# A change to a kernel

A Trainium2 kernel in raw Bass. Each change is traced through the code before it is run; then its result is given, and at the end why.

## The inputs

From the reference program:

~~~python
D_MODEL = 1024
BATCH = 1
SEQ = 256
DEPTH = 2
PLE_DIM = 256
N_NORMS = 6
EPS = 1e-6
D_RNN = 1024
N_RNN_BLOCKS = 16
RNN_BLOCK = D_RNN // N_RNN_BLOCKS
CONV_WIDTH = 4
LRU_C = 8.0
N_DIFF_HEADS = 8
DIFF_HEAD_DIM = 64
DIFF_V_DIM = 2 * DIFF_HEAD_DIM
D_QK = N_DIFF_HEADS * 2 * DIFF_HEAD_DIM
D_ATTN = N_DIFF_HEADS * DIFF_V_DIM
ROPE_THETA = 10000.0
Q_BLOCK = 128
D_FF = 3584
N_EXPERTS = 8
TOP_K = 2
N_DENSE_LAYERS = (DEPTH + 1) // 2
N_MOE_LAYERS = DEPTH // 2
D_IN = 2 * D_RNN + 2 * D_QK + D_ATTN + 2 * D_MODEL
SPLIT_POINTS = (D_RNN, 2 * D_RNN, 2 * D_RNN + D_QK, 2 * D_RNN + 2 * D_QK,
                2 * D_RNN + 2 * D_QK + D_ATTN, 2 * D_RNN + 2 * D_QK + D_ATTN + D_MODEL)
kernel_name = 'hybrid_rglru_diffattn_moe_block'
~~~

The reference program's inputs, by name, type and shape:

~~~text
x: float32 [1, 256, 1024]
p: float32 [2, 1, 256, 256]
positions: int32 [1, 256]
norm_g: float32 [2, 6, 1024]
w_in: float32 [2, 1024, 7168]
conv_w: float32 [2, 4, 1024]
conv_b: float32 [2, 1024]
lru_wa: float32 [2, 16, 64, 64]
lru_ba: float32 [2, 1024]
lru_wx: float32 [2, 16, 64, 64]
lru_bx: float32 [2, 1024]
lru_lam: float32 [2, 1024]
diff_lambda: float32 [2, 4, 64]
subln_g: float32 [2, 128]
w_proj_a: float32 [2, 1024, 1024]
w_proj_b: float32 [2, 1024, 1024]
w_out: float32 [2, 1024, 1024]
ffn_w_gate: float32 [1, 1024, 3584]
ffn_w_up: float32 [1, 1024, 3584]
ffn_w_down: float32 [1, 3584, 1024]
router_w: float32 [1, 1024, 8]
moe_w_gate: float32 [1, 8, 1024, 3584]
moe_w_up: float32 [1, 8, 1024, 3584]
moe_w_down: float32 [1, 8, 3584, 1024]
ple_w_proj: float32 [2, 256, 1024]
ple_w_gate: float32 [2, 1024, 1024]
~~~

## The kernel

This version passes the check below. Parts that the changes do not touch are left out, as marked.

~~~python
import math
from contextlib import ExitStack
import numpy as np
import concourse.bass as bass
from concourse import mybir
ALU = mybir.AluOpType
ACT = mybir.ActivationFunctionType
AX = mybir.AxisListType
F32 = mybir.dt.float32
F32R = mybir.dt.float32r
I32 = mybir.dt.int32
P = 128
D = 1024
SEQ = 256
DEPTH = 2
KT = D // P
BLK = SEQ // P
# ... lines 18 to 20 left out
EPS = 1e-6
# ... lines 22 to 56 left out
def bass_hybrid_rglru_diffattn_moe(nc, x, p, positions, norm_g, w_in, conv_w, conv_b, lru_wa, lru_ba, lru_wx,
# ... lines 58 to 61 left out
    with ctx:
# ... lines 63 to 66 left out
        def keep(name, shape, dt=F32):
            off = cursor[0]
            size = 4 * int(np.prod(shape[1:]))
            cursor[0] = off + (size + 31) // 32 * 32
            return at(name, off, shape, dt)
        raw = [keep(f"raw{i}", [P, CH]) for i in range(RAW)]
        first = cursor[0]
        whi = [keep(f"whi{i}", [P, CH], F32R) for i in range(SPL)]
        wlo = [keep(f"wlo{i}", [P, CH], F32R) for i in range(SPL)]
        X = keep("X", [P, BLK, D])
        PF = keep("PF", [P, DEPTH, PKT, SEQ])
        IDENT = keep("IDENT", [P, P])
        SGN = keep("SGN", [P, 1])
        ONES = keep("ONES", [P, P])
        BEFORE = keep("BEFORE", [P, P])
        IOTA = keep("IOTA", [P, P])
        MASK = keep("MASK", [P, SEQ])
        COS = keep("COS", [P, SEQ])
        SIN = keep("SIN", [P, SEQ])
        V1 = keep("V1", [P, 98])
        V2 = keep("V2", [P, P])
        SPLAM = keep("SPLAM", [P, DEPTH * KT])
        GSUB = keep("GSUB", [P, DEPTH])
# ... lines 90 to 95 stand in the diff
        JUNK = keep("JUNK", [P, 1])
        SM = keep("SM", [P, 144])
        RT = keep("RT", [P, 14, BLK, EXPERTS])
        AMX = keep("AMX", [P, 2, 4])
        ASUM = keep("ASUM", [P, 2, 4])
        AR = keep("AR", [P, 2, 4])
        JR = keep("JR", [P, BLK, MAX_JOBS + 1])
        JINFO = keep("JINFO", [P, 5], I32)
        def beside(off, phase):
            return off + (first + phase - off) % LANE
        arena = beside(cursor[0], MOVING)
        KB = 1024
        end = 229344
        a0 = arena
        HH = at("HH", a0, [P, KT, SEQ], F32R)
        HL = at("HL", a0 + 8 * KB, [P, KT, SEQ], F32R)
# ... lines 112 to 132 left out
        V = at("V", o_q + 16 * KB, [P, BLK, D])
# ... lines 134 to 149 left out
        PP = (at("PP0", o_sga, [P, BLK, D]), at("PP1", o_q + 16 * KB, [P, BLK, D]))
        PHI = at("PHI", o_rt + 12 * KB, [P, PKT, SEQ], F32R)
        PLO = at("PLO", o_rt + 14 * KB, [P, PKT, SEQ], F32R)
        GROW = (at("GROW0", o_q, [P, D]), at("GROW1", a1 + 56 * KB, [P, D]), at("GROW2", o_q + 8 * KB, [P, D]),
                at("GROW3", o_q, [P, D]), at("GROW4", a0 + 12 * KB, [P, D]), at("GROW5", o_q + 8 * KB, [P, D]))
        ZG = (at("ZG0", o_q + 4 * KB, [P, D]), at("ZG1", a1 + 60 * KB, [P, D]), at("ZG2", o_q + 12 * KB, [P, D]),
              at("ZG3", o_q + 4 * KB, [P, D]), at("ZG4", a0 + 52 * KB, [P, D]), at("ZG5", o_q + 12 * KB, [P, D]))
        ZGB = {2: at("ZGB2", o_q + 16 * KB, [P, D]), 5: at("ZGB5", o_sga, [P, D])}
        SQR = (at("SQR0", o_q + 20 * KB, [P, 256]), at("SQR1", o_sga + 4 * KB, [P, 256]))
        Z = (at("Z0", o_q, [P, BLK, D]), at("Z1", a0 + 16 * KB, [P, BLK, D]))
        HF = at("HF", o_rt, [P, KT, SEQ])
        HROW = at("HROW", o_rt + 8 * KB, [P, D])
        HTOK = at("HTOK", o_gel, [P, BLK, D])
# ... lines 163 to 169 left out
        FACC = at("FACC", o_q, [P, BLK, D])
        FTWO = at("FTWO", a0, [P, BLK, D])
        XROW = at("XROW", a0 + 8 * KB, [P, D])
# ... lines 173 to 177 left out
        JT = at("JT", o_m + 3 * KB, [P, 2 + 2 * BLK, MAX_EXTRA, EXPERTS])
        MA = at("MA", o_q + 8 * KB, [P, 2, 512])
        Y = at("Y", o_m + 4 * KB, [P, D])
# ... lines 181 to 201 left out
        def ssz(b, h):
            return STAT[:, 2 * b + h:2 * b + h + 1]
        def ssx(b, h):
            return STAT[:, 4 + 2 * b + h:5 + 2 * b + h]
        def stat(i, b):
            return STAT[:, 8 + 2 * i + b:9 + 2 * i + b]
        BZ, DZ, RZ, BX, DX, RC = range(6)
        LAST = STAT[:, 20:21]
        h_rows = nc.dram_tensor("h_rows", (SEQ, D), F32, kind="Internal").ap()
        y_rows = nc.dram_tensor("y_rows", (SLOTS + 1, D), F32, kind="Internal").ap()
        lists = nc.dram_tensor("lists", (SLOTS + TOKENS, 2), F32, kind="Internal").ap()
        B = [ctx.enter_context(nc.psum_tensor(f"bank{i}", [P, 512], F32)) for i in range(8)]
        def sem(name):
            return ctx.enter_context(nc.semaphore(name))
        s_w = [sem(f"s_w{i}") for i in range(RAW)]
        s_hi = sem("s_hi")
        s_lo = sem("s_lo")
        s_pe = sem("s_pe")
        s_ld0 = sem("s_ld0")
        s_ld1 = sem("s_ld1")
        s_ld2 = sem("s_ld2")
# ... lines 223 to 228 stand in the diff
        s_dc = sem("s_dc")
        s_tq = sem("s_tq")
        s_tb = sem("s_tb")
        s_tc = sem("s_tc")
        s_g = sem("s_g")
        s_gh = sem("s_gh")
        s_r0 = sem("s_r0")
        s_r1 = sem("s_r1")
        s_c0 = sem("s_c0")
        s_c1 = sem("s_c1")
        s_c2 = sem("s_c2")
        s_eva = sem("s_eva")
        s_evd = sem("s_evd")
        s_u = sem("s_u")
        s_gt = sem("s_gt")
        s_ga = sem("s_ga")
# ... lines 245 to 249 left out
        s_rc = sem("s_rc")
# ... lines 251 to 277 left out
        s_zq = sem("s_zq")
        s_zd = sem("s_zd")
        s_zh = sem("s_zh")
        s_zb = sem("s_zb")
        s_zs = sem("s_zs")
        s_zp = sem("s_zp")
        s_xn = sem("s_xn")
        s_xq = sem("s_xq")
        s_xb = sem("s_xb")
        s_xs = sem("s_xs")
# ... lines 288 to 349 left out
        def by_halves(row):
            return row.rearrange("p (a n) -> p a n", a=2)
        def half(h):
            return slice(512 * h, 512 * h + 512)
        def order(n, b, h):
            return 2 * b + h + 1 if n in (1, 4) else 2 * h + b + 1
        def zcount(n, b, h):
            return 4 * n + order(n, b, h)
        def xcount(n, b, h):
            return 4 * n + 2 * b + h + 1
        def pcount(n, b, h):
            return {2: 0, 4: 5, 5: 9}[n] + order(n, b, h)
        def part(q):
            return slice(512 + 256 * q, 768 + 256 * q)
        def hcount(m, b, h):
            return 4 * (m if m < 4 else m - 1) + (2 * h + b + 1 if m in (0, 3) else 2 * b + h + 1)
# ... lines 366 to 371 stand in the diff
        T_BANK = (((4, 6), (5, 7)), ((2, 3), (2, 3)), ((2, 3), (2, 3)), ((6, 7), (2, 3)), ((2, 3), (2, 3)),
                  ((6, 7), (2, 3)))
        ROW_BANK = (7, 1)
        TURN_BANK = (3, 7)
        @block.sync
        def _(sp):
            def load(b, jobs, src, k):
                if isinstance(jobs, int) and b + FFN * jobs < RAW:
                    pass
                else:
                    sp.wait_ge(s_lo, 2 * (b - RAW + 1) + 2 * FFN * jobs)
                sp.dma_start(raw[b % RAW][:, :].rearrange("p (k n) -> p k n", k=k), src).then_inc(s_w[b % RAW], 16)
            def mixer(layer):
                b = BASE[layer]
                wi = rows(w_in[layer])
                for c in range(28):
# ... lines 388 to 394 left out
                    col = GROUP[c // 4] * D + (c % 4) * 256
# ... lines 396 to 446 left out
                    e = sp.value_load(JINFO[0:1, 1 + extra:2 + extra], min_val=0, max_val=EXPERTS - 1)
                    expert(EXPERTS + extra, e)
            quarters(MOE0, jobs, ple_w_gate[1])
            for blk in range(BLK):
                for h in range(2):
                    sp.wait_ge(s_xn, xcount(5, blk, h))
                    sp.dma_start(out[0, P * blk:P * blk + P, half(h)], X[:, blk, half(h)]).then_inc(s_out, 16)
            sp.wait_ge(s_out, 64)
        @block.gpsimd
        def _(pool):
            pool.memset(IDENT[:, :], 0.0).then_inc(s_pool, 1)
            pool.memset(SGN[:, :], 1.0).then_inc(s_sgn, 1)
            pool.memset(ONES[:, :], 1.0).then_inc(s_pool, 1)
            pool.memset(BEFORE[:, :], 1.0).then_inc(s_pool, 1)
            pool.memset(MASK[:, :], 0.0).then_inc(s_pool, 1)
# ... lines 462 to 467 stand in the diff
            pool.wait_ge(s_pool, 8)
            pool.affine_select(out=IDENT[:, :], in_=IDENT[:, :], compare_op=ALU.not_equal, fill=1.0, base=0,
                               pattern=[[-1, P]], channel_multiplier=1).then_inc(s_pool, 1)
            for n, (row, fill) in enumerate(((96, -1.0), (64, 1.0), (32, -1.0))):
                pool.wait_ge(s_sgn, n + 1)
                pool.affine_select(out=SGN[:, :], in_=SGN[:, :], compare_op=ALU.is_ge, fill=fill, base=-row,
                                   pattern=[[0, 1]], channel_multiplier=1).then_inc(s_sgn, 1)
            pool.affine_select(out=BEFORE[:, :], in_=BEFORE[:, :], compare_op=ALU.is_gt, fill=0.0, base=0,
                               pattern=[[1, P]], channel_multiplier=-1).then_inc(s_pool, 1)
            pool.affine_select(out=MASK[:, P:SEQ], in_=MASK[:, P:SEQ], compare_op=ALU.is_ge, fill=NEG, base=0,
                               pattern=[[-1, P]], channel_multiplier=1).then_inc(s_pool, 1)
            def gates(layer):
                for kind, w in enumerate((lru_wa, lru_wx)):
                    pairs = w[layer].rearrange("(t h) c d -> h c t d", h=2)
                    for h in range(2):
                        pool.dma_start(BD[HD * h:HD * h + HD, kind, :, HD * h:HD * h + HD], pairs[h]).then_inc(s_bd, 16)
            pool.wait_ge(s_bdz, 1)
            gates(0)
            def exchange(layer):
                for i in range(8):
                    n = 8 * layer + i
                    pool.wait_ge(s_eva, eva(layer, 4 + i))
                    if i < 4:
                        pool.wait_ge(s_u, 4 * layer + 4)
                    else:
                        pool.wait_ge(s_qr, n - 3)
                    for q in range(4):
# ... lines 495 to 504 stand in the diff
            gain_row(GROW[2], 0, 5, s_g)
            pool.wait_ge(s_pe, 2 * (GATE0 + 2))
            pool.memset(BD[:, :, :, :], 0.0).then_inc(s_bdz, 1)
# ... lines 508 to 513 stand in the diff
            gain_row(HROW, 1, 2, s_gh)
            pool.wait_ge(s_xn, xcount(3, 1, 1))
            pool.memset(NONE[:, :, :], 0.0).then_inc(m_no, 1)
            pool.memset(Y[:, :], 0.0).then_inc(m_no, 1)
            pool.iota(TW[:, :, :, 0], [[P, BLK], [0, 2]], base=0, channel_multiplier=1,
                      allow_small_or_imprecise_dtypes=True).then_inc(m_no, 1)
            pool.wait_ge(m_no, 3)
            pool.dma_start(lists.rearrange("(j s) w -> s j w", s=TOKENS), NONE[:, :, :]).then_inc(m_lz, 16)
            pool.dma_start(y_rows[TOKENS * (EXPERTS - 1):SLOTS, :].rearrange("(j s) d -> s j d", s=TOKENS),
                           Y[:, :].unsqueeze(1).to_broadcast([P, MAX_EXTRA + 1, D])).then_inc(m_yd, 16)
            pool.dma_start(y_rows[SLOTS:SLOTS + 1, :], Y[0:1, :]).then_inc(m_yd, 16)
            for b in range(BLK):
                pool.wait_ge(r_ht, 2 * b + 2)
                pool.dma_start(h_rows[P * b:P * b + P, :], HTOK[:, b, :]).then_inc(m_hd, 16)
            pool.wait_ge(m_lz, 16)
            pool.wait_ge(m_rows, 1)
# ... lines 530 to 567 left out
        def _(act):
            chain = [0]
            def link(ins):
                chain[0] += 1
                ins.then_inc(s_ac, 1)
                act.wait_ge(s_ac, chain[0])
# ... lines 574 to 602 left out
            def square_z(n, b, h):
                if n in (0, 3):
# ... lines 605 to 608 left out
                    square(B[Z_BANK[b][h]][:, :], ssz(b, h), s_zq)
                elif n == 1:
# ... lines 611 to 614 left out
                    square(B[Z_BANK[b][h]][:, :], ssz(b, h), s_zq)
                else:
                    act.wait_ge(s_zp, pcount(n, b, h))
                    src = FACC if n == 4 else Z[n // 3]
                    square(src[:, b, part(0) if n != 4 and (b, h) == (1, 1) else half(h)], ssz(b, h), s_zq)
            def root_z(n, b):
                act.wait_ge(s_zb, 2 * n + b + 1)
                halved = n in (2, 5) and b == 1
                if halved:
                    act.wait_ge(s_zd, n // 3 + 1)
                else:
                    act.wait_ge(s_zq, zcount(n, b, 1))
                nc.scalar.activation(stat(DZ, b), LAST[:, 0:1] if halved else ssz(b, 1), ACT.Sqrt, bias=stat(BZ, b),
                                     scale=1.0 / D).then_inc(s_zs, 1)
            def square_x(m, b):
                for h in range(2):
# ... lines 631 to 634 left out
                    square(X[:, b, half(h)], ssx(b, h), s_xq)
            def root_x(m, b):
                act.wait_ge(s_xb, 2 * m + b + 1)
                act.wait_ge(s_xq, 4 * m + 2 * b + 2)
                nc.scalar.activation(stat(DX, b), ssx(b, 1), ACT.Sqrt, bias=stat(BX, b),
                                     scale=1.0 / D).then_inc(s_xs, 1)
# ... lines 641 to 653 left out
            for b in range(BLK):
                root_x(0, b)
# ... lines 656 to 678 left out
            def table(f):
                if tables[0]:
                    act.wait_ge(s_tb, tables[0])
                tables[0] += 1
                nc.scalar.activation(JUNK[:, :], EPSC[:, :], f).then_inc(s_tb, 1)
# ... lines 684 to 687 left out
            def gate_functions(layer, j):
                for t in (2 * j, 2 * j + 1):
# ... lines 690 to 692 left out
                    link(nc.scalar.activation(T2[:, t, :], bank[:, 0:SEQ], ACT.Sigmoid, bias=V2[:, 80 + col:81 + col]))
                    nc.scalar.activation(IG[:, t, :], bank[:, SEQ:], ACT.Sigmoid, bias=V2[:, 96 + col:97 + col])
# ... lines 695 to 703 left out
            def mixer(layer):
                b = BASE[layer]
                for c in range(MIX - 4):
# ... lines 707 to 716 left out
                    elif 12 <= c < 16:
                        if c == 12:
                            act.wait_ge(s_rc, 6 * layer + 2)
                        for k in range(BLK):
                            ins = nc.scalar.activation(V[:, k, 256 * (c - 12):256 * (c - 11)],
                                                       B[c % 3][:, 256 * k:256 * k + 256], ACT.Copy,
                                                       scale=stat(RC, k))
# ... lines 724 to 732 left out
                    if c == 6:
                        act.wait_ge(s_ga, KT * (layer + 1))
                        act.wait_ge(s_iu, layer + 1)
                        nc.scalar.activation(SQ[:, :, :], TH[:, :, :], ACT.Sqrt).then_inc(s_sq, 1)
# ... lines 737 to 772 left out
                    if c == 25:
                        act.wait_ge(s_om, HEADS * (layer + 1))
                        nc.scalar.activation(HSD[:, :], B[3][:, 0:2 * HEADS], ACT.Sqrt, bias=EPSC[:, 0:1],
# ... lines 776 to 796 left out
            def gate_part(layer, jobs, q):
                if q == 0:
                    act.wait_ge(s_zh, layer + 1)
                else:
                    act.wait_ge(s_pe, 2 * ((MOE0 if layer else GATE0) + 4) + 2 * FFN * jobs)
                act.wait_ge(s_rc, 6 * layer + 6)
                nc.scalar.activation(Z[layer][:, 1, part(q)], B[PP_LAST[q]][:, 0:256], ACT.Sigmoid,
                                     scale=stat(RC, 1)).then_inc(s_pg, 1)
            def gate(layer, jobs, b, h):
                n = 3 * layer + 2
                if b == 0:
                    act.wait_ge(s_z, (10 if layer else 6) + h)
                else:
                    act.wait_ge(s_pe, 2 * ((MOE0 if layer else GATE0) + 2 * h + 2) + 2 * FFN * jobs)
                act.wait_ge(s_rc, 2 * n + b + 1)
                nc.scalar.activation(by_halves(Z[layer][:, b, half(h)]), straight(B[PP_BANK[b][h]]), ACT.Sigmoid,
                                     scale=stat(RC, b)).then_inc(s_pg, 1)
            mixer(0)
            split_p(0)
            square_z(0, 0, 0)
            hi(MIX - 1)
# ... lines 818 to 828 stand in the diff
            high(1, 1, 1)
            embed(0, 1, 0)
# ... lines 831 to 838 stand in the diff
            def dense(s, b, it):
                for n in range(2):
                    nb = b + n + SPL
                    act.wait_ge(s_w[nb % RAW], 16 * (nb // RAW + 1) + 32 * it)
                    for e in range(2):
                        act.wait_ge(s_pe, 2 * (b + n) + e + 1 + 24 * it)
                        r = slice(HC * e, HC * e + HC)
                        nc.scalar.activation(whi[nb % SPL][:, r], raw[nb % RAW][:, r], ACT.Copy).then_inc(s_hi, 1)
                q = (b - FFN0) // 2 % 2
                act.wait_ge(f_g, s + 3)
                nc.scalar.activation(FS[:, q, :], FS[:, q, :], ACT.Silu).then_inc(f_s, 1)
                act.wait_ge(f_a, s + 3)
                nc.scalar.activation(FH[:, bass.ds(2 * s, 2), :] if not isinstance(s, int) else pair(FH, s),
                                     FA[:, q, :].rearrange("p (t s) -> p t s", t=2), ACT.Copy).then_inc(f_h, 1)
            for s in range(2):
                dense(s, FFN0 + 2 * s, 0)
# ... lines 855 to 858 left out
            for d in range(12):
                if d == 8:
                    table(ACT.Sqrt)
# ... lines 862 to 864 left out
            root_z(1, 0)
            square_z(1, 1, 0)
            high(2, 0, 0)
            hi(GATE0 + 1)
            square_z(1, 1, 1)
            root_z(1, 1)
            high(2, 0, 1)
            hi(GATE0 + 2)
            high(2, 1, 0)
            high(2, 1, 1)
            for b in range(BLK):
                square_x(2, b)
            for b in range(BLK):
                root_x(2, b)
            hi(GATE0 + 3)
            table(ACT.Sigmoid)
            gate(0, 0, 0, 0)
            square_z(2, 0, 0)
            gate(0, 0, 1, 0)
# ... lines 884 to 904 stand in the diff
            square_z(3, 0, 0)
            hi(BASE[1] + MIX - 1)
            square_z(3, 1, 0)
            hi(PLEP1)
            square_z(3, 0, 1)
            root_z(3, 0)
            hi(MOE0)
            gained(4, 0, 0, HF, s_hf)
            square_z(3, 1, 1)
            root_z(3, 1)
            gained(4, 0, 1, HF, s_hf)
            square_x(4, 0)
            root_x(4, 0)
            gained(4, 1, 0, HF, s_hf)
            gained(4, 1, 1, HF, s_hf)
            square_x(4, 1)
            root_x(4, 1)
# ... lines 922 to 925 left out
            table(ACT.Exp)
# ... lines 927 to 944 left out
            def job(j, last):
                nc.scalar.activation(JUNK[:, :], EPSC[:, :], ACT.Silu)
                for c in range(FFN):
# ... lines 948 to 956 left out
                    if c in GATED:
                        f = GATED.index(c)
# ... lines 959 to 961 left out
                    if c - 1 in TURN_M:
                        f = TURN_M.index(c - 1)
# ... lines 964 to 966 left out
                    if c in TURN_X:
                        u = TURN_X.index(c)
# ... lines 969 to 974 left out
            table(ACT.Sqrt)
            square_z(4, 0, 0)
            square_z(4, 0, 1)
            root_z(4, 0)
            hi(MOE0 + 2, jobs, (0,))
            high(5, 0, 0)
            high(5, 0, 1)
            square_z(4, 1, 0)
            square_z(4, 1, 1)
            root_z(4, 1)
            hi(MOE0 + 2, jobs, (1,))
            high(5, 1, 0)
            high(5, 1, 1)
            square_x(5, 0)
            root_x(5, 0)
            square_x(5, 1)
            root_x(5, 1)
            hi(MOE0 + 3, jobs)
            table(ACT.Sigmoid)
            gate(1, jobs, 0, 0)
            square_z(5, 0, 0)
# ... lines 996 to 1009 stand in the diff
            chain = [0]
            def mark(ins):
                chain[0] += 1
                ins.then_inc(s_dc, 1)
                return chain[0]
            def link(ins):
                dve.wait_ge(s_dc, mark(ins))
            v = nc.vector
            def pair(t, i):
                return t[:, 2 * i:2 * i + 2, :]
            def bank2(n):
                return B[n][:, :].rearrange("p (t s) -> p t s", t=2)
            def lo(b, jobs=0):
                for e in range(2):
                    lo_half(b, e, jobs)
# ... lines 1025 to 1028 left out
                                ALU.subtract).then_inc(s_lo, 1)
            for s, n in ((f_g, 2), (f_a, 2), (m_a, 2), (m_tl, 1)):
                dve.sem_inc(s, n)
            def gcol(layer, n, t):
                i = (layer * N_NORMS + n) * KT + t
                return V1[:, i:i + 1]
            def rest(m, b, h):
                layer, n = m // 3, 2 * (m % 3)
                dve.wait_ge(s_hh, hcount(m, b, h))
                bank = B[T_BANK[m][b][h]]
                for i in range(4):
                    t = 4 * h + i
                    ins = v.scalar_tensor_tensor(out=HL[:, t, P * b:P * b + P], in0=bank[:, P * i:P * i + P],
                                                 scalar=gcol(layer, n, t), in1=HH[:, t, P * b:P * b + P].bitcast(F32),
                                                 op0=ALU.mult, op1=ALU.subtract)
                ins.then_inc(s_hl, 1)
# ... lines 1045 to 1061 stand in the diff
                link(v.tensor_copy(RINV[:, :], B[bank][:, 0:SEQ]))
            last_g = [[0, 0], [0, 0]]
            def gain_z(n, b, h):
                if n in (0, 1, 3):
                    dve.wait_ge(s_zq, zcount(n, b, h))
                    src = straight(B[Z_BANK[b][h]])
                else:
                    dve.wait_ge(s_zp, pcount(n, b, h))
                    src = by_halves((FACC if n == 4 else Z[n // 3])[:, b, half(h)])
                dve.wait_ge(s_g, 16 * (n + 1))
                dst = ZGB[n] if b == 1 and n in ZGB else ZG[n]
                if b == 1 and n not in ZGB:
                    dve.wait_ge(s_xn, xcount(n, 0, h))
                last_g[b][h] = mark(v.tensor_tensor(by_halves(dst[:, half(h)]), src, by_halves(GROW[n][:, half(h)]),
# ... lines 1076 to 1082 stand in the diff
                v.scalar_tensor_tensor(out=X[:, b, half(h)], in0=src[:, half(h)], scalar=stat(RZ, b),
                                       in1=X[:, b, half(h)], op0=ALU.mult, op1=ALU.add).then_inc(s_xn, 1)
            def add_z(n, b):
                inverse_z(n, b)
                for h in range(2):
                    add_half(n, b, h)
            def scaled(dst, src):
                return v.tensor_tensor(dst, src, RINV[:, :].unsqueeze(1).to_broadcast([P, 2, SEQ]), ALU.mult)
            def convolve(layer, j):
                link(scaled(RIN[:, 2 * j:2 * j + 2, 3:], bank2(j % 3)))
                dve.sem_inc(s_evd, 1)
                if j == 0:
                    dve.wait_ge(s_bdz if layer else s_pool, 3 if layer else 11)
                for tap in range(4):
                    for t in (2 * j, 2 * j + 1):
                        w = V2[:, (layer * 4 + tap) * KT + t:(layer * 4 + tap) * KT + t + 1]
# ... lines 1099 to 1154 left out
            def difference(layer, h):
                n, q = HEADS * layer + h, h % 2
                dve.wait_ge(s_ex, n + 1)
                link(v.reciprocal(AR[:, q, :], ASUM[:, q, :]))
# ... lines 1159 to 1179 left out
            def constants():
# ... lines 1181 to 1189 left out
                link(v.reciprocal(s1, s1))
# ... lines 1191 to 1199 left out
            def mixer(layer):
                b = BASE[layer]
                for c in range(MIX - 4):
# ... lines 1203 to 1252 left out
                    if c == 25:
                        dve.wait_ge(s_os, layer + 1)
                        v.reciprocal(HRS[:, :], HSD[:, :]).then_inc(s_or, 1)
# ... lines 1256 to 1276 left out
                                ALU.subtract).then_inc(s_pl, 1)
            def embedded(layer, b, h):
                i = 5 * layer + order(2, b, h)
                dve.wait_ge(s_pp, 4 * layer + 4)
                dve.wait_ge(s_pg, i)
                z = Z[layer][:, b, half(h)]
                v.tensor_tensor(z, z, PP[layer][:, b, half(h)], ALU.mult).then_inc(s_zp, 1)
            def embedded_part(layer, q):
                n = 3 * layer + 2
                dve.wait_ge(s_pg, 5 * layer + 4 + q)
                z = Z[layer][:, 1, part(q)]
                ins = v.tensor_tensor(z, z, PP[layer][:, 1, part(q)], ALU.mult)
                ins.then_inc(s_zp, 1)
                dve.wait_ge(s_zp, pcount(n, 1, 1) + q)
                if q == 0:
                    dve.wait_ge(s_g, 16 * (n + 1))
# ... lines 1293 to 1298 stand in the diff
            link(v.tensor_scalar(TT[:, 0, :], POSF[:, :], IFR[:, 0:1], None, ALU.mult))
            magic = 1.5 * 2.0 ** 23
            link(v.tensor_scalar(TT[:, 1, :], TT[:, 0, :], 1.0 / (2 * math.pi), None, ALU.mult))
            link(v.tensor_scalar(TT[:, 1, :], TT[:, 1, :], magic, None, ALU.add))
            link(v.tensor_scalar(TT[:, 1, :], TT[:, 1, :], -magic, None, ALU.add))
            c1 = 6.28125
            c2 = math.floor((2 * math.pi - c1) * 2.0 ** 20) / 2.0 ** 20
            c3 = 2 * math.pi - c1 - c2
            for c in (c1, c2, c3):
                link(v.scalar_tensor_tensor(out=TT[:, 0, :], in0=TT[:, 1, :], scalar=-c, in1=TT[:, 0, :],
                                            op0=ALU.mult, op1=ALU.add))
            link(v.tensor_scalar(TT[:, 0, :], TT[:, 0, :], 3.1415925, -3.1415925, ALU.min, ALU.max))
            link(v.scalar_tensor_tensor(out=TT[:, 2, :], in0=TT[:, 0, :], scalar=-1.0, in1=TT[:, 0, :],
                                        op0=ALU.mult, op1=ALU.max))
            v.tensor_scalar(TT[:, 1, :], TT[:, 2, :], -1.0, math.pi / 2, ALU.mult, ALU.add).then_inc(s_r0, 1)
            for b in range(BLK):
                bias_x(0, b)
            for b in range(BLK):
                inverse_x(0, b)
            lo(0)
            dve.wait_ge(s_tc, 2)
            for h in range(2):
                for b in range(BLK):
                    rest(0, b, h)
            for b in range(1, SPL):
                lo(b)
            dve.wait_ge(s_tc, 2)
            dve.wait_ge(s_ld2, 16 * N_LD2)
            lam = V2[:, 112:128]
            v.scalar_tensor_tensor(out=SM[:, 16:32], in0=lam, scalar=-1.0, in1=lam, op0=ALU.mult, op1=ALU.min)
            v.tensor_scalar(SM[:, 32:48], lam, -1.0, 0.0, ALU.mult, ALU.max)
            dl = DL[:, :, :].rearrange("p (a b) d -> p a b d", b=2)
            link(v.tensor_tensor(TT[:, 3, :].rearrange("p (a d) -> p a d", a=4), dl[:, :, 0, :], dl[:, :, 1, :],
                                 ALU.mult))
            v.tensor_reduce(SM[:, 68:72], TT[:, 3, :].rearrange("p (a d) -> p a d", a=4), AX.X,
                            ALU.add).then_inc(s_c0, 1)
# ... lines 1335 to 1349 stand in the diff
            rest(1, 1, 0)
# ... lines 1351 to 1359 stand in the diff
                fs, fa = (t[:, q, :].rearrange("p (t s) -> p t s", t=2) for t in (FS, FA))
                for n in range(2):
                    nb = b + n + SPL
                    for e in range(2):
                        dve.wait_ge(s_hi, 2 * nb + e + 1 + 24 * it)
                        r = slice(HC * e, HC * e + HC)
                        v.tensor_tensor(wlo[nb % SPL][:, r], raw[nb % RAW][:, r], whi[nb % SPL][:, r].bitcast(F32),
                                        ALU.subtract).then_inc(s_lo, 1)
                    if n == 0:
                        if isinstance(s, int) and s == 0:
                            inverse_row(2, 6)
                        scaled(fs, bank2(2 * q)).then_inc(f_g, 1)
                    else:
                        ins = scaled(fa, bank2(2 * q + 1))
                ins.then_inc(f_u, 1)
                dve.wait_ge(f_u, s + 1)
# ... lines 1376 to 1388 left out
            bias_z(1, 0)
            gain_z(1, 0, 1)
            add_z(1, 0)
            gain_z(1, 1, 0)
            bias_z(1, 1)
            rest(2, 0, 0)
            lo_half(GATE0 + 1, 0)
            gain_z(1, 1, 1)
            add_z(1, 1)
            lo_half(GATE0 + 1, 1)
            rest(2, 0, 1)
            lo(GATE0 + 2)
            rest(2, 1, 0)
            rest(2, 1, 1)
            for b in range(BLK):
                bias_x(2, b)
            for b in range(BLK):
                inverse_x(2, b)
# ... lines 1407 to 1431 stand in the diff
            gain_z(3, 0, 0)
            bias_z(3, 0)
            lo(BASE[1] + MIX - 1)
            bias_z(3, 1)
            lo(PLEP1)
            gain_z(3, 0, 1)
            add_z(3, 0)
            gain_z(3, 1, 0)
            lo(MOE0)
            gain_z(3, 1, 1)
            add_z(3, 1)
            def tokens(b):
                for h in range(2):
                    v.scalar_tensor_tensor(out=HTOK[:, b, half(h)], in0=X[:, b, half(h)], scalar=stat(RC, b),
                                           in1=HROW[:, half(h)], op0=ALU.mult, op1=ALU.mult).then_inc(r_ht, 1)
# ... lines 1447 to 1452 left out
            for b in range(BLK):
                bias_x(4, b)
                inverse_x(4, b)
                dve.wait_ge(s_rc, 9 + b)
# ... lines 1457 to 1469 left out
            equal = mark(v.tensor_tensor(CMP[:, 1, :, :, :], other, own, ALU.is_equal))
            greater = mark(v.tensor_tensor(CMP[:, 0, :, :, :], other, own, ALU.is_gt))
            dve.wait_ge(s_dc, equal)
            link(v.tensor_tensor(CMP[:, 1, :, :, :], CMP[:, 1, :, :, :],
                                 LOWER[:, :, :].unsqueeze(1).to_broadcast(every), ALU.mult))
            dve.wait_ge(s_dc, greater)
# ... lines 1476 to 1483 left out
            v.tensor_tensor(SM[:, 50:52], SM[:, 50:52], STAT[:, 8 + 2 * RC:10 + 2 * RC], ALU.mult).then_inc(r_d, 1)
# ... lines 1485 to 1496 left out
            mine, slots, index = JT[:, 0], JT[:, 1:1 + BLK], JT[:, 1 + 2 * BLK]
# ... lines 1498 to 1502 left out
            v.tensor_tensor(index, mine, each(expert), ALU.mult)
# ... lines 1504 to 1507 left out
            v.tensor_reduce(SM[:, 141:141 + MAX_EXTRA], index, AX.X, ALU.add)
# ... lines 1509 to 1520 left out
            def places():
# ... lines 1522 to 1527 left out
                link(v.reciprocal(rt1(W1), rt1(W1)))
# ... lines 1529 to 1555 left out
            with dve.Fori(0, jobs) as j:
                for c in range(FFN):
# ... lines 1558 to 1562 left out
                    if c in PAIRED:
                        f = PAIRED.index(c)
# ... lines 1565 to 1573 left out
                    if c - 1 in TURN_M:
                        f = TURN_M.index(c - 1)
# ... lines 1576 to 1578 left out
                    if c in TURN_X:
                        u = TURN_X.index(c)
# ... lines 1581 to 1593 left out
            bias_z(4, 0)
            gain_z(4, 0, 1)
            add_z(4, 0)
# ... lines 1597 to 1601 left out
            bias_z(4, 1)
            inverse_z(4, 1)
            add_half(4, 1, 0)
            rest(5, 0, 1)
            add_half(4, 1, 1)
            lo_half(MOE0 + 2, 0, jobs)
            rest(5, 1, 0)
            lo_half(MOE0 + 2, 1, jobs)
            rest(5, 1, 1)
            bias_x(5, 0)
            inverse_x(5, 0)
            bias_x(5, 1)
            inverse_x(5, 1)
            lo(MOE0 + 3, jobs)
            embedded(1, 0, 0)
            gain_z(5, 0, 0)
            bias_z(5, 0)
            embedded(1, 1, 0)
# ... lines 1620 to 1629 stand in the diff
            mm = nc.tensor.matmul
            def turns(row):
                return row.rearrange("p (a n) -> p n a", a=2)
            def three_turned(dst, w, x, sl_w, sl_x, start, stop):
                wh, wl = w[0][sl_w], w[1][sl_w]
                xh, xl = x[0][sl_x], x[1][sl_x]
                for n, (a, b) in enumerate(((xh, wh), (xh, wl), (xl, wh))):
                    ins = mm(dst, a, turns(b), start=start and n == 0, stop=stop and n == 2, skip_group_check=True)
                return ins
            def three(dst, w, x, sl_w, sl_x, weights_stay, start, stop):
                wh, wl = w[0][sl_w], w[1][sl_w]
                xh, xl = x[0][sl_x], x[1][sl_x]
                if not weights_stay and dst.shape[-1] == 512:
                    return three_turned(dst, w, x, sl_w, sl_x, start, stop)
                terms = ((wh, xh), (wh, xl), (wl, xh)) if weights_stay else ((xh, wh), (xh, wl), (xl, wh))
# ... lines 1645 to 1744 left out
            def inverse_row(m, bank):
                pe.wait_ge(s_rc, 2 * m + 2)
                for b in range(BLK):
                    ins = nc.tensor.transpose(B[bank][:, P * b:P * b + P], stat(RC, b).to_broadcast([P, P]),
# ... lines 1749 to 1890 left out
            def embed(layer):
                b = (PP0, PLEP1)[layer]
                pe.wait_ge(s_pl, layer + 1)
                for blk in range(BLK):
                    for h in range(2):
                        last = (blk, h) == (1, 1)
                        for k in range(PKT):
                            split(b, k)
                            ins = three(B[PP_BANK[blk][h]][:, :], wslot(b), (PHI, PLO),
                                        (A, slice(D * k + 512 * h, D * k + 512 * h + 512)),
# ... lines 1901 to 1960 left out
            def down(d, k, blk, h):
                b = FFN0 + GU + d
                split(b, k)
                return three(B[Z_BANK[blk][h]][:, :], wslot(b), (FH, FL),
                             (A, slice(D * k + 512 * h, D * k + 512 * h + 512)),
# ... lines 1966 to 2036 left out
            with pe.Fori(0, jobs) as j:
                for c in range(FFN):
# ... lines 2039 to 2042 left out
                    if c < WIDE:
# ... lines 2044 to 2046 left out
                        for k in range(2):
                            kt = 2 * (part % 4) + k
                            split(b, k, j)
                            for h in range(2):
                                ins = three_turned(B[2 * h + part // 4][:, :], wslot(b), (XGH, XGL),
                                                   (A, slice(D * k + 512 * h, D * k + 512 * h + 512)),
# ... lines 2053 to 2067 left out
                    else:
# ... lines 2069 to 2073 left out
                        for k in range(2):
                            split(b, k, j)
                            for h in range(2):
                                ins = three_turned(B[4 + h][:, :], wslot(b), (ATH, ATL),
                                                   (A, slice(D * k + 512 * h, D * k + 512 * h + 512)),
                                                   (A, 2 * d + k, A), d == 0 and k == 0, d == 13 and k == 1)
                            ins.then_inc(s_pe, 1)
                    if c in TURN_M:
                        f = TURN_M.index(c)
# ... lines 2083 to 2088 left out
                    if c in TURN_X:
                        u = TURN_X.index(c)
# ... lines 2091 to 2115 left out
def kernel(**inputs):
# ... lines 2117 to 2128 left out
    args.append(nc.dram_tensor("out_0_dram", (1, SEQ, D), F32, kind="ExternalOutput").ap())
# ... lines 2130 to 2132 left out
~~~

## The check

Each version is built for the chip and then run in the instruction-level simulator with its race detector on. The run must end, and the outputs must be finite and agree with the reference within bounds. A version can fail by a data race, a semaphore race, a deadlock, NaN or inf, wrong values, a read of memory that it has not written, or a refusal by the build. The simulator fills memory that was never written with NaN and refuses most reads of bytes that still belong to an earlier tile.

## Change 1, to the kernel above

~~~diff
--- before.py
+++ after.py
@@ -90,6 +90,7 @@
         NLAM = keep("NLAM", [P, DEPTH])
         EPSC = keep("EPSC", [P, 1])
         RW = keep("RW", [P, KT, EXPERTS])
+        MHALF = keep("MHALF", [P, 1])
         SQJ = keep("SQJ", [P, 512])
         RINV = keep("RINV", [P, SEQ])
         STAT = keep("STAT", [P, 24])
@@ -223,6 +224,7 @@
         s_ldx = [sem(f"s_ldx{b}") for b in range(BLK)]
         s_bd = sem("s_bd")
         s_bdz = sem("s_bdz")
+        s_half = sem("s_half")
         s_pool = sem("s_pool")
         s_sgn = sem("s_sgn")
         s_ac = sem("s_ac")
@@ -366,6 +368,7 @@
         def tcount(m, b, h):
             return 4 * m + (2 * h + b + 1 if m == 0 else 2 * b + h + 1)
         block = ctx.enter_context(nc.Block())
+        ROOTS = (0, 2, 4, 5)
         Z_BANK = ((4, 5), (6, 7))
         PP_BANK = ((0, 4), (1, 5))
         PP_LAST = (5, 0)
@@ -462,6 +465,7 @@
             pool.memset(EPSC[:, :], EPS).then_inc(s_pool, 1)
             pool.memset(RIN[:, :, 0:3], 0.0).then_inc(s_pool, 1)
             pool.memset(JR[:, :, EXPERTS:], -1.0).then_inc(s_pool, 1)
+            pool.memset(MHALF[:, :], -0.5).then_inc(s_half, 1)
             pool.memset(BD[:, :, :, :], 0.0).then_inc(s_bdz, 1)
             pool.iota(IOTA[:, :], [[1, P]], base=0, channel_multiplier=0,
                       allow_small_or_imprecise_dtypes=True).then_inc(s_pool, 1)
@@ -495,10 +499,21 @@
                         r, other = 32 * q, 32 * (q ^ 1)
                         pool.dma_start(QW[r:r + 32, i % 4, :, :], QT[other:other + 32, i % 3, :, :]).then_inc(s_qs[i % 4], 16)
             exchange(0)
+            def power_z(n, b):
+                pool.wait_ge(s_zb, 2 * n + b + 1)
+                nc.gpsimd.tensor_tensor(stat(RZ, b), stat(BZ, b), MHALF[:, :], ALU.pow).then_inc(s_zs, 1)
+            def power_x(m, b):
+                pool.wait_ge(s_xb, 2 * m + b + 1)
+                nc.gpsimd.tensor_tensor(stat(RC, b), stat(BX, b), MHALF[:, :], ALU.pow).then_inc(s_rc, 1)
             def gain_row(dst, layer, n, s):
                 pool.dma_start(dst[:, :], norm_g[layer, n:n + 1].partition_broadcast(P)[:, 0, :]).then_inc(s, 16)
             pool.wait_ge(s_yb, 2)
             gain_row(GROW[0], 0, 1, s_g)
+            pool.wait_ge(s_half, 1)
+            for b in range(BLK):
+                power_z(0, b)
+            for b in range(BLK):
+                power_x(1, b)
             pool.wait_ge(f_l, FT // 2)
             gain_row(GROW[1], 0, 3, s_g)
             pool.wait_ge(s_pe, 2 * (FFN0 + FFN))
@@ -508,6 +523,10 @@
             pool.memset(RIN[:, :, 0:3], 0.0).then_inc(s_bdz, 1)
             pool.wait_ge(s_bdz, 3)
             gates(1)
+            for b in range(BLK):
+                power_z(2, b)
+            for b in range(BLK):
+                power_x(3, b)
             exchange(1)
             pool.wait_ge(s_yb, 4)
             gain_row(GROW[3], 1, 1, s_g)
@@ -818,11 +837,9 @@
             square_z(0, 1, 0)
             hi(PP0)
             square_z(0, 0, 1)
-            root_z(0, 0)
             hi(FFN0)
             high(1, 0, 0)
             square_z(0, 1, 1)
-            root_z(0, 1)
             high(1, 0, 1)
             embed(0, 0, 0)
             high(1, 1, 0)
@@ -831,8 +848,6 @@
             hi(FFN0 + 1)
             for b in range(BLK):
                 square_x(1, b)
-            for b in range(BLK):
-                root_x(1, b)
             embed(0, 0, 1)
             embed(0, 1, 1)
             hi(FFN0 + 2)
@@ -884,21 +899,16 @@
             hi(BASE[1])
             square_z(2, 1, 0)
             gate(0, 0, 0, 1)
+            gate_part(0, 0, 0)
             square_z(2, 0, 1)
-            gate_part(0, 0, 0)
             square_z(2, 1, 1)
             gate_part(0, 0, 1)
-            table(ACT.Sqrt)
-            root_z(2, 0)
-            root_z(2, 1)
             for h in range(2):
                 for b in range(BLK):
                     high(3, b, h)
             hi(BASE[1] + 1)
             for b in range(BLK):
                 square_x(3, b)
-            for b in range(BLK):
-                root_x(3, b)
             hi(BASE[1] + 2)
             mixer(1)
             split_p(1)
@@ -996,14 +1006,12 @@
             gate(1, jobs, 1, 0)
             square_z(5, 1, 0)
             gate(1, jobs, 0, 1)
-            table(ACT.Sqrt)
+            gate_part(1, jobs, 0)
             square_z(5, 0, 1)
-            root_z(5, 0)
-            table(ACT.Sigmoid)
-            gate_part(1, jobs, 0)
             square_z(5, 1, 1)
             gate_part(1, jobs, 1)
             table(ACT.Sqrt)
+            root_z(5, 0)
             root_z(5, 1)
         @block.vector
         def _(dve):
@@ -1045,17 +1053,34 @@
             def bias_z(n, b):
                 dve.wait_ge(s_zq, zcount(n, b, 0))
                 v.tensor_scalar(stat(BZ, b), ssz(b, 0), 1.0 / D, EPS, ALU.mult, ALU.add).then_inc(s_zb, 1)
+            by_power = [0, 0]
+            def mean_z(n, b):
+                dve.wait_ge(s_zq, zcount(n, b, 0))
+                link(v.tensor_scalar(stat(BZ, b), ssz(b, 0), 1.0 / D, EPS, ALU.mult, ALU.add))
+                dve.wait_ge(s_zq, zcount(n, b, 1))
+                return v.scalar_tensor_tensor(out=stat(BZ, b), in0=ssz(b, 1), scalar=1.0 / D, in1=stat(BZ, b),
+                                              op0=ALU.mult, op1=ALU.add)
             def bias_last(n):
-                dve.wait_ge(s_zq, zcount(n, 1, 0))
-                link(v.tensor_scalar(stat(BZ, 1), ssz(1, 0), 1.0 / D, EPS, ALU.mult, ALU.add))
-                dve.wait_ge(s_zq, zcount(n, 1, 1))
-                v.scalar_tensor_tensor(out=stat(BZ, 1), in0=ssz(1, 1), scalar=1.0 / D, in1=stat(BZ, 1), op0=ALU.mult,
-                                       op1=ALU.add).then_inc(s_zb, 1)
+                if n == 5:
+                    mean_z(n, 1).then_inc(s_zb, 1)
+                else:
+                    by_power[1] = mark(mean_z(n, 1))
+            def mean_last(n):
+                dve.wait_ge(s_zd, n // 3 + 1)
+                dve.wait_ge(s_dc, by_power[1])
+                v.scalar_tensor_tensor(out=stat(BZ, 1), in0=LAST[:, 0:1], scalar=1.0 / D, in1=stat(BZ, 1),
+                                       op0=ALU.mult, op1=ALU.add).then_inc(s_zb, 1)
+            def mean_x(m, b):
+                dve.wait_ge(s_xq, 4 * m + 2 * b + 1)
+                link(v.tensor_scalar(stat(BX, b), ssx(b, 0), 1.0 / D, EPS, ALU.mult, ALU.add))
+                dve.wait_ge(s_xq, 4 * m + 2 * b + 2)
+                v.scalar_tensor_tensor(out=stat(BX, b), in0=ssx(b, 1), scalar=1.0 / D, in1=stat(BX, b), op0=ALU.mult,
+                                       op1=ALU.add).then_inc(s_xb, 1)
             def bias_x(m, b):
                 dve.wait_ge(s_xq, 4 * m + 2 * b + 1)
                 v.tensor_scalar(stat(BX, b), ssx(b, 0), 1.0 / D, EPS, ALU.mult, ALU.add).then_inc(s_xb, 1)
             def inverse_x(m, b):
-                dve.wait_ge(s_xs, 2 * m + b + 1)
+                dve.wait_ge(s_xs, 2 * ROOTS.index(m) + b + 1)
                 v.reciprocal(stat(RC, b), stat(DX, b)).then_inc(s_rc, 1)
             def inverse_row(i, bank):
                 dve.wait_ge(s_rt, i)
@@ -1076,7 +1101,8 @@
                                                     ALU.mult))
             def inverse_z(n, b):
                 dve.wait_ge(s_zs, 2 * n + b + 1)
-                link(v.reciprocal(stat(RZ, b), stat(DZ, b)))
+                if n not in (0, 2):
+                    link(v.reciprocal(stat(RZ, b), stat(DZ, b)))
             def add_half(n, b, h):
                 src = ZGB[n] if b == 1 and n in ZGB else ZG[n]
                 dve.wait_ge(s_dc, last_g[b][h])
@@ -1293,6 +1319,8 @@
                 else:
                     v.tensor_tensor_reduce(SQR[layer][:, :], z, z, 1.0, 0.0, ALU.mult, ALU.add,
                                            LAST[:, 0:1]).then_inc(s_zd, 1)
+                    if n == 2:
+                        mean_last(n)
                 last_g[1][1] = mark(v.tensor_tensor(ZGB[n][:, part(q)], z, GROW[n][:, part(q)], ALU.mult))
             dve.wait_ge(s_ld0, 16 * N_LD0)
             link(v.tensor_copy(POSF[:, :], POSI[:, :]))
@@ -1335,15 +1363,15 @@
             mixer(0)
             split_p(0)
             gain_z(0, 0, 0)
-            bias_z(0, 0)
             lo(MIX - 1)
-            bias_z(0, 1)
             lo(PP0)
+            mean_z(0, 0).then_inc(s_zb, 1)
             gain_z(0, 0, 1)
             add_z(0, 0)
             gain_z(0, 1, 0)
             lo(FFN0)
             rest(1, 0, 0)
+            mean_z(0, 1).then_inc(s_zb, 1)
             gain_z(0, 1, 1)
             add_z(0, 1)
             rest(1, 0, 1)
@@ -1351,9 +1379,7 @@
             rest(1, 1, 1)
             lo(FFN0 + 1)
             for b in range(BLK):
-                bias_x(1, b)
-            for b in range(BLK):
-                inverse_x(1, b)
+                mean_x(1, b)
             lo(FFN0 + 2)
             def dense(s, b, it):
                 q = (b - FFN0) // 2 % 2
@@ -1407,25 +1433,25 @@
             lo(GATE0 + 3)
             embedded(0, 0, 0)
             gain_z(2, 0, 0)
-            bias_z(2, 0)
             embedded(0, 1, 0)
             gain_z(2, 1, 0)
             lo(BASE[1])
             embedded(0, 0, 1)
             gain_z(2, 0, 1)
             embedded_part(0, 0)
+            mean_z(2, 0).then_inc(s_zb, 1)
             bias_last(2)
+            inverse_z(2, 0)
+            add_half(2, 0, 0)
             embedded_part(0, 1)
-            add_z(2, 0)
+            add_half(2, 0, 1)
             add_z(2, 1)
             for h in range(2):
                 for b in range(BLK):
                     rest(3, b, h)
             lo(BASE[1] + 1)
             for b in range(BLK):
-                bias_x(3, b)
-            for b in range(BLK):
-                inverse_x(3, b)
+                mean_x(3, b)
             lo(BASE[1] + 2)
             mixer(1)
             split_p(1)
@@ -1620,10 +1646,10 @@
             gain_z(5, 1, 0)
             embedded(1, 0, 1)
             gain_z(5, 0, 1)
-            add_z(5, 0)
             embedded_part(1, 0)
             bias_last(5)
             embedded_part(1, 1)
+            add_z(5, 0)
             add_z(5, 1)
         @block.tensor
         def _(pe):
~~~

### Trace

1. Hunks in order.
 - `MHALF` [P,1], 32 bytes per partition in `keep`. New semaphore `s_half`. `ROOTS = (0, 2, 4, 5)`.
 - Pool: a memset of `MHALF`; `power_z` reads BZ and `MHALF`, writes RZ, increments `s_zs`; `power_x` reads BX, writes RC, increments `s_rc`. They are called for n=0, m=1 after `GROW[0]`, and for n=2, m=3 after `gates(1)`.
 - ACT: `root_z` for n=0 and 2 and `root_x` for m=1 and 3 go, with one Sqrt table. `gate_part(.,.,0)` moves before `square_z(.,0,1)`. `root_z(5,0)` moves to the end.
 - DVE: `mean_z`, `mean_last` and `mean_x` are added; `bias_last` is rebuilt; `inverse_x` gets a new index; `inverse_z` skips the reciprocal for 0 and 2; `add_half(2,0,*)` is split around `embedded_part(0,1)`; `add_z(5,0)` moves later.

2. Space and shift. One [P,1] float takes 32 bytes after rounding. `arena` is rounded by `beside`, whose `LANE` is left out, so the total cannot be formed. The growth is small, and the names after `MHALF` take their offsets from the same cursor.

3. Who writes `MHALF`? `pool.memset(MHALF[:, :], -0.5).then_inc(s_half, 1)` is followed by `pool.wait_ge(s_half, 1)` before the first power. That also meets the Trainium skill's warning on the GPSIMD page that consecutive Pool instructions are not a barrier.

4. Is the Pool operation legal? All operands are [P,1] F32 columns of SBUF tensors; none is PSUM, which Pool may not touch. `ALU.pow` on Pool: the Trainium skill gives no list of Pool ALU operators, so a refusal cannot be excluded, but no printed line or page forbids it. Columns: BZ 8-9, DZ 10-11, RZ 12-13, BX 14-15, DX 16-17, RC 18-19, LAST 20; nothing overlaps.

5. Values. `mean_z` forms ssz0/D + EPS, then adds ssz1/D. The power -0.5 gives what Sqrt then reciprocal gave. For n=2, b=1, ssz(1,1) covers only `part(0)`, and `mean_last` adds LAST/D before `s_zb`. The sum is complete.

6. Counts of `s_zs`. n=0 from Pool gives 1, 2; n=1 from ACT 3, 4; n=2 from Pool 5, 6; n=3 to 5 from ACT 7 to 12. `inverse_z` waits 2n+b+1. Can two engines' increments cross? ACT `root_z(1,0)` needs `s_zb` 3, which DVE raises only after `inverse_z(0,1)` saw `s_zs` 2. Pool's 5 needs `s_zb` 5, raised after DVE passed `s_zs` 4. `root_z(3,0)` needs `s_zb` 7, after DVE passed 6. No crossing is possible.

7. Counts of `s_xs`. Only m=0, 2, 4, 5 raise it: 1-2, 3-4, 5-6, 7-8. `2 * ROOTS.index(m) + b + 1` gives 1, 3, 5, 7 for b=0. `s_xb` still rises twice per m, since `mean_x` replaces `bias_x`; `root_x(2,0)` waits for 5, correct.

8. Counts of `s_rc`. m=1 now rises by Pool to 3, 4, then `inverse_x(2,*)` on DVE to 5, 6. Could DVE's 5 come before Pool's 4, with no `s_xs` wait between? In `dense`, `inverse_row(2, 6)` waits `s_rt` 2; the PE `inverse_row` waits `s_rc` at `2 * m + 2`, that is 4 for m=1. The call site of the PE side is left out, but this row is the one computed from m=1. So DVE passes after 4. For m=3, ACT waits `s_rc` 8 (`6 * layer + 2`) in mixer 1, and its output feeds all that precedes `inverse_x(4,*)`. Ordered.

9. Overwrites of columns shared with Pool. Pool's read of BX for m=1 ends before `s_rc` 4, hence before `bias_x(2,0)` by the chain of step 8. BZ(0) is rewritten by `bias_z(1,0)` after `s_zs` 1. RZ from n=1 is read by `add_half(1,b,h)`; those raise `s_xn`, ACT squares X, and DVE later raises `s_zb` 5, so Pool's write follows. RC of m=2 is read by `gate_part(0, 0, 1)`; `power_x(3,b)` needs `s_xb` 7, after `square_x(3,*)`, later on the ACT queue, a strict FIFO by the skill's TensorE page. RC of m=0 is read in mixer 0 before `square_x(1)`, likewise.

10. First block, by hand. ACT squares in order (0,0), (1,0), (0,1), (1,1); `order(0,...)` gives 1, 2, 3, 4. DVE after `lo(PP0)` runs `mean_z(0,0)`: waits 1, then 3. ACT reaches 3 after `hi(PP0)` without needing a later DVE step; `gain_z(0,0,1)` waited for 3 there already. Pool then raises `s_zs` 1 and `add_z(0,0)` runs. `rest(1,0,0)` needs `high(1,0,0)`, which follows `hi(FFN0)`; `square_z(0,1,1)` is next on ACT, so `mean_z(0,1)` gets 4. `mean_x(1,*)` waits `s_xq` 5 to 8, after `hi(FFN0 + 1)`, the point where `bias_x` waited. No cycle appears.

11. Is Pool there in time? For n=0 it passes `s_yb` 2 and loads `GROW[0]`, which `gain_z(0,*)` needs anyway. It waits `f_l` only after `power_x(1,1)`, and `f_l` belongs to the later FFN. For n=2 it needs `s_pe` at GATE0+2 and `s_bdz` 3, reached by its own memsets (1, 2, 3). `lo(GATE0 + 3)` on DVE precedes the wait for `s_zs` 5, so PE is not starved.

12. Block n=2. ACT: gate(0,0), square, gate(1,0), square (1,0), gate(0,1), gate_part 0, squares (0,1), (1,1), gate_part 1; `s_pg` still goes 1 to 5. Does moved `gate_part(0,0,0)` wait on something behind it? It waits `s_zh` 1, whose incrementer is left out; the square it now precedes reads Z in SBUF, not bank 5. DVE: `embedded(0,0,1)` raises `s_zp` 3, `embedded_part(0,0)` 4; `mean_z(2,0)` waits `s_zq` 9, 11; `bias_last(2)` waits 10, 12. ACT's square (1,1) needs `s_zp` 4, already raised. Then `inverse_z(2,0)` gets Pool's 5. `embedded_part(0,1)` needs `s_pg` 5, free of DVE's sum.

13. DVE read after write on BZ(1). `by_power[1] = mark(mean_z(n, 1))` and `dve.wait_ge(s_dc, by_power[1])` cover it; LAST is covered by `s_zd` 1. Inside `mean_z` and `mean_x` the first step is a `link`. The VectorE page warns that DRAIN does not make such reads safe; the waits do.

14. `add_half(2,0,0)` early: `last_g[0][0]` comes from `gain_z(2,0,0)`. `s_xn` rises in order (0,0), (0,1), (1,0), (1,1), matching `xcount`. ZG2 at o_q+12K is untouched by `embedded_part(0,1)`, which writes Z0, SQR0 at 20K and ZGB2 at 16K. ACT without `root_z(2,*)` enters `high(3,0,0)` sooner, writing HH; `gate_part(0,0,1)` waited `s_pe` for GATE0+4, so the gate matmuls on HH are done.

15. Block n=5. `bias_z(5,0)` raises `s_zb` 11, `bias_last` 12. `embedded_part(1,1)` needs `s_pg` 10 from `gate_part(1, jobs, 1)`, ahead of the roots. Then `root_z(5,0)` and `root_z(5,1)` raise 11, 12, and both `add_z` follow. SQR1 at o_sga+4K and ZGB5 at o_sga do not touch ZG5 at o_q+12K.

16. Weighing. The riskiest new access is Pool's write of RC for m=1 under a semaphore shared with DVE; it closes by `pe.wait_ge(s_rc, 2 * m + 2)` and `inverse_row(2, 6)`. What remains is acceptance of `pow` on Pool and the small space growth. The forecast is a pass.

Verdict before the run: it passes the check (chance of passing: 88 in 100).

### Result

The version passed the check. It also gave the right result on a Trainium2 chip.

## Why change 1 passed

A near version deadlocked:

~~~text
DeadlockException: Deadlock detected!
simulate(): machine quiescent with 49 timeline(s) still parked — deadlock:
  core 0 I-10313: parked on SemWait { wait: SyncWait { sync_type: semaphore, id: 107, ant_name: Some("s_lo"), wait_mode: sem_ge_imm, wait_value: Some(173), wait_reg: None }, receive_overhead_ns: 29 }
  core 0 I-10332: 
~~~

From that version to this one:

~~~diff
--- before.py
+++ after.py
@@ -369,4 +369,5 @@
             return 4 * m + (2 * h + b + 1 if m == 0 else 2 * b + h + 1)
         block = ctx.enter_context(nc.Block())
+        ROOTS = (0, 2, 4, 5)
         Z_BANK = ((4, 5), (6, 7))
         PP_BANK = ((0, 4), (1, 5))
@@ -1080,5 +1081,5 @@
                 v.tensor_scalar(stat(BX, b), ssx(b, 0), 1.0 / D, EPS, ALU.mult, ALU.add).then_inc(s_xb, 1)
             def inverse_x(m, b):
-                dve.wait_ge(s_xs, 2 * m + b + 1)
+                dve.wait_ge(s_xs, 2 * ROOTS.index(m) + b + 1)
                 v.reciprocal(stat(RC, b), stat(DX, b)).then_inc(s_rc, 1)
             def inverse_row(i, bank):
~~~

The place most easily broken is the count of `s_xs`. `root_x` now runs on ACT only for m = 0, 2, 4 and 5, so the semaphore reaches 2 after m = 0 and 4 after m = 2. `dve.wait_ge(s_xs, 2 * ROOTS.index(m) + b + 1)` asks 3 and 4 for m = 2, which are the values those increments give.

The near version kept `2 * m + b + 1`, so `inverse_x(2, 0)` waits for 5. The next increment is `root_x(4, 0)`, far behind `gate(0, 0, 0, 0)` on ACT, and that gate waits `s_rc` 5, which only `inverse_x(2, 0)` raises. DVE never gets to `lo(GATE0 + 3)`, so `s_lo` stops. The message shows an instruction, I-10313, parked on `s_lo` at 173. It does not name the `s_xs` wait; likely 173 is the first half of block `GATE0 + 3`, since each block raises `s_lo` twice, but the constants behind GATE0 are left out.

The rule comes from the code: a wait on a cumulative count must not ask for more than the increments that can still be made before it is passed.

The trace in hindsight. The forecast was right. Step 7 decided it: it listed the m values that still raise `s_xs` and matched them to the waits 1, 3, 5, 7, which is the line the near version lacks. Step 16 named the shared `s_rc` as riskiest; the near run shows the `s_xs` count as another place that breaks. The pass settles the doubts of steps 2 and 4: the build took the added space and `ALU.pow` on Pool, and the chip gave the right result. Step 8 rested on the left-out call of the PE `inverse_row`, and step 12 on the left-out incrementer of `s_zh`.

To carry over. When some calls that raise a cumulative semaphore are removed or moved to another engine, recount every later wait on it, including waits for the calls that stay.
